# A change to a kernel

A Trainium2 kernel in Tile for eight cores. Each change is traced through the code before it is run; then its result is given, and at the end why.

## The inputs

From the reference program:

~~~python
D_MODEL = 1024
BATCH = 1
SEQ = 512
DEPTH = 2
HEAD_DIM = 64
MIX_WIDTH = D_MODEL
ATT_Q_HEADS = (MIX_WIDTH // 2) // HEAD_DIM
ATT_KV_HEADS = 2
ATT_GROUP = ATT_Q_HEADS // ATT_KV_HEADS
ATT_WIDTH = ATT_Q_HEADS * HEAD_DIM
ATT_KV_WIDTH = ATT_KV_HEADS * HEAD_DIM
WINDOW = 128
BLOCK = 128
RWKV_HEADS = (MIX_WIDTH // 4) // HEAD_DIM
RWKV_WIDTH = RWKV_HEADS * HEAD_DIM
DECAY_LORA = 64
ICLR_LORA = 64
GATE_LORA = 128
RWKV_GN_EPS = 64e-5
CONV_WIDTH = MIX_WIDTH - ATT_WIDTH - RWKV_WIDTH
CONV_K = 3
ATT_PROJ_WIDTH = ATT_WIDTH + 2 * ATT_KV_WIDTH
RWKV_SIZES = (RWKV_WIDTH, RWKV_WIDTH, RWKV_WIDTH, DECAY_LORA, ICLR_LORA, GATE_LORA)
RWKV_PROJ_WIDTH = 3 * RWKV_WIDTH + DECAY_LORA + ICLR_LORA + GATE_LORA
CONV_PROJ_WIDTH = 3 * CONV_WIDTH
PROJ_WIDTH = ATT_PROJ_WIDTH + RWKV_PROJ_WIDTH + CONV_PROJ_WIDTH
D_FF = 2816
N_MOD = 9
EPS = 1e-6
kernel_name = "hymba_style_hybrid_swa_rwkv7_shortconv_macaron_adaln"
_drawn_inputs = setup_float32
def setup_float32(seed: int = 0) -> dict:
    key = jax.random.key(0)
    ks = iter(jax.random.split(key, 32))
    nrm = lambda shape, s: jax.random.normal(next(ks), shape, jnp.float32) * s
    L, D = DEPTH, D_MODEL
    return {
        'x': nrm((BATCH, SEQ, D), 1.0),
        'c': nrm((BATCH, D), 1.0),
        'w_ada': nrm((L, D, N_MOD * D), 0.1 * D ** -0.5),
        'b_ada': nrm((L, N_MOD * D), 0.01),
        'g_ffn1': 1.0 + nrm((L, D), 0.05),
        'w_ffn1_in': nrm((L, D, 2 * D_FF), D ** -0.5),
        'w_ffn1_out': nrm((L, D_FF, D), D_FF ** -0.5),
        'g_mix': 1.0 + nrm((L, D), 0.05),
        'w_mix_in': nrm((L, D, PROJ_WIDTH), D ** -0.5),
        'w_mix_out': nrm((L, MIX_WIDTH, D), MIX_WIDTH ** -0.5),
        'att_q_gain': 1.0 + nrm((L, HEAD_DIM), 0.05),
        'att_k_gain': 1.0 + nrm((L, HEAD_DIM), 0.05),
        'att_sinks': nrm((L, ATT_Q_HEADS), 1.0),
        'rwkv_mu': jax.random.uniform(next(ks), (L, RWKV_PROJ_WIDTH), jnp.float32),
        'rwkv_w0': jax.random.uniform(next(ks), (L, RWKV_WIDTH), jnp.float32, -6.0, -1.0),
        'rwkv_w_w2': nrm((L, DECAY_LORA, RWKV_WIDTH), 0.1 * DECAY_LORA ** -0.5),
        'rwkv_a0': nrm((L, RWKV_WIDTH), 0.1),
        'rwkv_a_w2': nrm((L, ICLR_LORA, RWKV_WIDTH), 0.1 * ICLR_LORA ** -0.5),
        'rwkv_g_w2': nrm((L, GATE_LORA, RWKV_WIDTH), GATE_LORA ** -0.5),
        'rwkv_k_k': 1.0 + nrm((L, RWKV_WIDTH), 0.1),
        'rwkv_k_a': 1.0 + nrm((L, RWKV_WIDTH), 0.1),
        'rwkv_r_k': nrm((L, RWKV_HEADS, HEAD_DIM), 0.1),
        'rwkv_gn_w': 1.0 + nrm((L, RWKV_WIDTH), 0.05),
        'rwkv_gn_b': nrm((L, RWKV_WIDTH), 0.01),
        'conv_w': nrm((L, CONV_K, CONV_WIDTH), CONV_K ** -0.5),
        'g_ffn2': 1.0 + nrm((L, D), 0.05),
        'w_ffn2_in': nrm((L, D, 2 * D_FF), D ** -0.5),
        'w_ffn2_out': nrm((L, D_FF, D), D_FF ** -0.5),
    }
def setup_float32(seed=0):
    import zlib
    import numpy as np
    out = dict(_drawn_inputs(seed))
    spreads = {}
    factors = {'att_q_gain': 6.777,
     'att_k_gain': 7.327,
     'att_sinks': 12.419,
     'rwkv_w_w2': 8.0,
     'rwkv_a0': 3.526,
     'rwkv_a_w2': 3.645,
     'rwkv_gn_w': 3.338,
     'rwkv_gn_b': 8.0}
    for name, (base, spread) in spreads.items():
        noise = np.random.default_rng([zlib.crc32(name.encode()), seed]).standard_normal(out[name].shape)
        drawn = base * np.exp(spread * noise) if base else spread * noise
        out[name] = __import__('jax').numpy.asarray(drawn.astype(out[name].dtype))
    for name, factor in factors.items():
        out[name] = (out[name] * factor).astype(out[name].dtype)
    return out
def setup_inputs():
    return {k: jnp.asarray(v).astype(jnp.bfloat16) for k, v in setup_float32(0).items()}
~~~

## The kernel

This version passes the check below.

~~~python
from concourse import mybir
import concourse.bass as bass
from concourse.masks import make_identity
BF = mybir.dt.bfloat16
F32 = mybir.dt.float32
FH = mybir.dt.float16
I32 = mybir.dt.int32
ALU = mybir.AluOpType
AF = mybir.ActivationFunctionType
EPS = 1e-6
GN_EPS = 64e-5
NEG = -1e30
E05 = 0.6065306597126334
RSK, RS1, RS0 = 7.091169937227611, -3.334380736793054, 4.997306299611438
NP = 4
TOK = 512 // NP
OWN = TOK // 8
WB = 2
def input_shard_spec():
    return {}
def kernel(tc, ins, outs):
    nc = tc.nc
    V, S, T, Pl = nc.vector, nc.scalar, nc.tensor, nc.gpsimd
    r = nc.sync.partition_id()
    ra = nc.scalar.partition_id()
    head = r // 2
    kvh = r // 4
    oth = r + 1 - 2 * (r % 2)
    ds = bass.ds
    SYNC = mybir.DependencyInfo(mybir.DependencyClass.Sync, mybir.DependencyReason.DATA)
    hist = []
    small = []
    limit = [800000]
    def load(dst, src, nbytes, after=None):
        if not nbytes and after is None:
            nc.scalar.dma_start(dst, src)
            return
        i = nc.sync.dma_start(dst, src)
        for q in small[:2]:
            nc.sync.dma_start(*q)
        del small[:2]
        if after:
            tc.add_manual_dep(i.ins, after.ins.name, SYNC, reason="window")
        tot = 0
        for (j, b) in reversed(hist):
            tot += b
            if tot >= limit[0]:
                tc.add_manual_dep(i.ins, j.ins.name, SYNC, reason="pace")
                break
        hist.append((i, nbytes))
    import contextlib
    st = contextlib.ExitStack()
    with st, tc.block(name="body", schedule_with_timeline_sim=True):
        wp = st.enter_context(tc.sbuf_pool(name="wts", bufs=1))
        wp2 = st.enter_context(tc.sbuf_pool(name="wts2", bufs=2))
        cp = st.enter_context(tc.sbuf_pool(name="consts", bufs=1))
        wk = st.enter_context(tc.sbuf_pool(name="work", bufs=WB))
        ps2 = st.enter_context(tc.psum_pool(name="ps2", bufs=2))
        ps1 = st.enter_context(tc.psum_pool(name="ps1", bufs=1))
        def bank(tag, dt=F32, n=512):
            return (ps1 if tag in ("mm", "at") else ps2).tile([128, n], dt, name=tag)
        def wv(name, l):
            return ins[name][l].rearrange("(kt p) c -> p kt c", p=128)
        fin, fout, wmi, wmo = {}, {}, {}, {}
        def load_ffn_in(l, f, after=None):
            fin[l, f] = wp2.tile([128, 8, 704], BF, name="fin")
            wi = wv(f"w_ffn{f}_in", l)
            for k in range(2):
                for g in range(2):
                    load(fin[l, f][:, 4 * k:4 * k + 4, g * 352:(g + 1) * 352], wi[:, 4 * k:4 * k + 4, ds(r * 352 + g * 2816, 352)], 360448, after)
        def load_ffn_out(l, f, after=None):
            w = ins[f"w_ffn{f}_out"]
            fout[l, f] = wp2.tile([128, 3, 1024], BF, name="fout")
            for a in range(2):
                load(fout[l, f][:, a, :], w[l, ds(r * 352 + 128 * a, 128), :], 262144, after)
            Pl.memset(fout[l, f][0:32, 2, :], 0.0)
            load(fout[l, f][32:128, 2, :], w[l, ds(r * 352 + 256, 96), :], 196608, after)
        def load_mix(l, after=None):
            w = wmi[l] = wp.tile([128, 8, 736], BF, name=f"wmi{l}")
            s = wv("w_mix_in", l)
            def piece(dst, n, off):
                load(w[:, :, dst:dst + n], s[:, :, off if isinstance(off, slice) else ds(off, n)], 2048 * n * (2 if n < 256 else 1), after)
            piece(128, 64, head * 64 + 1024)
            piece(192, 64, head * 64 + 768)
            piece(256, 256, slice(1536, 1792))
            piece(512, 64, kvh * 64 + 640)
            piece(576, 32, r * 32 + 1280)
            piece(608, 32, oth * 32 + 1280)
            piece(0, 64, r * 64)
            piece(64, 64, kvh * 64 + 512)
            piece(640, 32, r * 32 + 1792)
            piece(672, 32, r * 32 + 2048)
            piece(704, 32, r * 32 + 2304)
            o = wmo[l] = wp.tile([128, 1024], BF, name=f"wmo{l}")
            load(o[0:64, :], ins["w_mix_out"][l, ds(r * 64, 64), :], 131072, after)
            load(o[64:96, :], ins["w_mix_out"][l, ds(r * 32 + 512, 32), :], 65536, after)
            load(o[96:128, :], ins["w_mix_out"][l, ds(r * 32 + 768, 32), :], 65536, after)
        vrow1 = cp.tile([128, 128], BF, name="vrow1")
        vrow2 = cp.tile([72, 128], BF, name="vrow2")
        vrow3 = cp.tile([32, 128], BF, name="vrow3")
        Pl.memset(vrow3[:], 0.0)
        kp = lambda ap: ap.rearrange("l (k p) -> (l k) p", p=128)
        warm = cp.tile([128, 1], F32, name="warm")
        V.memset(warm[:], 0.0)
        S.activation(warm[:], warm[:], AF.Tanh)
        crow = cp.tile([8, 128], BF, name="crow")
        nc.sync.dma_start(crow[:], kp(ins["c"][:, :]))
        wada = [wp.tile([128, 8, 1152], BF, name="wada")]
        for k in range(2):
            load(wada[0][:, 4 * k:4 * k + 4, 0:384], wv("w_ada", 0)[:, 4 * k:4 * k + 4, ds(r * 384, 384)], 393216)
        xo = wk.tile([128, 1024], BF, name="ho")
        for p in range(NP):
            load(xo[p * OWN:(p + 1) * OWN, :], ins["x"][0, ds(ra * OWN + p * TOK, OWN), :], 0)
        small.append((vrow1[0:8, :], kp(ins["c"][:, :])))
        small.append((vrow1[8:24, :], kp(ins["g_ffn1"][:, :])))
        small.append((vrow1[56:128, :], kp(ins["b_ada"][0:1, :])))
        small.append((vrow1[24:40, :], kp(ins["g_mix"][:, :])))
        small.append((vrow1[40:56, :], kp(ins["g_ffn2"][:, :])))
        mu = ins["rwkv_mu"]
        small.append((vrow3[0:2, 0:64], mu[:, ds(head * 64 + 256, 64)]))
        small.append((vrow3[0:2, 64:128], mu[:, ds(head * 64, 64)]))
        small.append((vrow3[2:4, :], mu[:, 768:896]))
        small.append((vrow3[4:6, :], mu[:, 896:1024]))
        small.append((vrow3[6:8, 64:96], mu[:, ds(r * 32 + 512, 32)]))
        small.append((vrow3[6:8, 96:128], mu[:, ds(oth * 32 + 512, 32)]))
        small.append((vrow3[8:10, 0:64], ins["rwkv_w0"][:, ds(head * 64, 64)]))
        small.append((vrow3[8:10, 64:128], ins["rwkv_a0"][:, ds(head * 64, 64)]))
        small.append((vrow3[10:12, 0:64], ins["rwkv_k_k"][:, ds(head * 64, 64)]))
        small.append((vrow3[12:14, 0:64], ins["rwkv_k_a"][:, ds(head * 64, 64)]))
        small.append((vrow3[14:16, 0:64], ins["rwkv_r_k"].rearrange("l h d -> l (h d)")[:, ds(head * 64, 64)]))
        small.append((vrow3[16:18, 0:32], ins["rwkv_gn_w"][:, ds(r * 32, 32)]))
        small.append((vrow3[18:20, 0:32], ins["rwkv_gn_b"][:, ds(r * 32, 32)]))
        small.append((vrow3[20:26, 0:32], ins["conv_w"].rearrange("l k c -> (l k) c")[:, ds(r * 32, 32)]))
        small.append((vrow3[26:28, 0:64], ins["att_q_gain"][:, :]))
        small.append((vrow3[28:30, 0:64], ins["att_k_gain"][:, :]))
        sinkb = cp.tile([128, 2], BF, name="sinkb")
        small.append((sinkb[:], ins["att_sinks"][:, ds(r, 1)].rearrange("l o -> o l").to_broadcast([128, 2])))
        w3 = cp.tile([128, 2, 128], BF, name="w3")
        V.memset(w3[:], 0.0)
        small.append((w3[0:64, :, 0:64], ins["rwkv_w_w2"].rearrange("l k c -> k l c")[:, :, ds(head * 64, 64)]))
        small.append((w3[64:128, :, 64:128], ins["rwkv_a_w2"].rearrange("l k c -> k l c")[:, :, ds(head * 64, 64)]))
        wg2 = cp.tile([128, 2, 32], BF, name="wg2")
        small.append((wg2[:], ins["rwkv_g_w2"].rearrange("l k c -> k l c")[:, :, ds(r * 32, 32)]))
        load_ffn_in(0, 1)
        load_ffn_out(0, 1)
        for k in range(4):
            load(wada[0][:, 2 * k:2 * k + 2, 384:1152], wv("w_ada", 0)[:, 2 * k:2 * k + 2, ds(r * 768 + 3072, 768)], 393216)
        load_mix(0)
        def load_later(after):
            load(vrow2[:], kp(ins["b_ada"][1:2, :]), 0, after)
            load_ffn_in(0, 2, after)
            load_ffn_out(0, 2, after)
            wada.append(wp.tile([128, 8, 1152], BF, name="wada"))
            for q in range(4):
                load(wada[1][:, 2 * q:2 * q + 2, :], wv("w_ada", 1)[:, 2 * q:2 * q + 2, ds(r * 1152, 1152)], 589824, after)
            load_ffn_in(1, 1, after)
            load_ffn_out(1, 1, after)
            load_mix(1, after)
        ident = cp.tile([128, 128], BF, name="ident")
        make_identity(nc, ident[:])
        identh = cp.tile([128, 128], FH, name="identh")
        V.tensor_copy(identh[:], ident[:])
        identf = cp.tile([128, 128], F32, name="identf")
        V.tensor_copy(identf[:], ident[:])
        nident = cp.tile([64, 64], BF, name="nident")
        V.tensor_scalar(nident[:], ident[0:64, 0:64], -1.0, None, op0=ALU.mult)
        onesD = cp.tile([128, 128], BF, name="onesD")
        V.memset(onesD[:], 1.0 / 1024.0)
        ones1 = cp.tile([128, 64], BF, name="ones1")
        V.memset(ones1[:], 1.0)
        onesf = cp.tile([128, 128], F32, name="onesf")
        V.memset(onesf[:], 1.0)
        blk2 = cp.tile([128, 2], BF, name="blk2")
        V.memset(blk2[:], 0.0)
        V.memset(blk2[0:64, 0:1], 1.0 / 64.0)
        V.memset(blk2[64:128, 1:2], 1.0 / 64.0)
        zcol = cp.tile([128, 4], F32, name="zcol")
        V.memset(zcol[:], 0.0)
        maskS = cp.tile([128, 256], BF, name="maskS")
        Pl.memset(maskS[:], 0.0)
        Pl.affine_select(out=maskS[:, 0:128], in_=maskS[:, 0:128], pattern=[[1, 128]], compare_op=ALU.is_gt,
                         fill=NEG, base=0, channel_multiplier=-1)
        Pl.affine_select(out=maskS[:, 128:256], in_=maskS[:, 128:256], pattern=[[-1, 128]], compare_op=ALU.is_ge,
                         fill=NEG, base=0, channel_multiplier=1)
        maskA = cp.tile([128, 256], F32, name="maskA")
        Pl.memset(maskA[:, 0:128], -1.0)
        Pl.memset(maskA[:, 128:256], 1.0)
        Pl.affine_select(out=maskA[:, 0:128], in_=maskA[:, 0:128], pattern=[[1, 128]], compare_op=ALU.is_gt,
                         fill=0.0, base=0, channel_multiplier=-1)
        Pl.affine_select(out=maskA[:, 128:256], in_=maskA[:, 128:256], pattern=[[1, 128]], compare_op=ALU.is_ge,
                         fill=0.0, base=0, channel_multiplier=-1)
        Pl.memset(maskA[0:64, 64:128], 0.0)
        Pl.memset(maskA[0:64, 192:256], 0.0)
        scm = cp.tile([64, 256], F32, name="scm")
        V.memset(scm[:], 1.0)
        for q in range(4):
            V.memset(scm[:, 64 * q:64 * q + 1], 0.0)
        bk2 = [cp.tile([128, 2, 2, 128], FH, name=f"bk2_{p}") for p in range(2)]
        for p in range(2):
            Pl.memset(bk2[p][:], 0.0)
        eps65 = cp.tile([64, 2, 4, 65], F32, name="eP65")
        V.memset(eps65[:], 1.0)
        mhalf = cp.tile([128, 1], F32, name="mhalf")
        V.memset(mhalf[:], -0.5)
        def rsqrt(x, shape, nm):
            sl = (slice(0, shape[0]),) + tuple(slice(0, s) for s in shape[1:])
            y = wk.tile([128] + shape[1:], F32, name=f"rsy_{nm}")[sl]
            t = wk.tile([128] + shape[1:], F32, name=f"rst_{nm}")[sl]
            if nm in ('g0', 'g1'):
                Pl.tensor_tensor(y, x, mhalf[sl[0]].to_broadcast(shape), op=ALU.pow)
                return y
            ti = wk.tile([128] + shape[1:], I32, name=f"rsi_{nm}")[sl]
            V.tensor_scalar(ti, x.bitcast(I32), 1, None, op0=ALU.arith_shift_right)
            V.tensor_scalar(y.bitcast(I32), ti, -1.0, 1597463007.0, op0=ALU.mult, op1=ALU.add)
            V.tensor_tensor(t, y, y, op=ALU.mult)
            V.tensor_tensor(t, t, x, op=ALU.mult)
            V.scalar_tensor_tensor(t, t, RS1, t, op0=ALU.add, op1=ALU.mult)
            V.scalar_tensor_tensor(y, t, RS0, y, op0=ALU.add, op1=ALU.mult)
            return y
        cT = cp.tile([128, 8], BF, name="cT")
        cth = cp.tile([128, 8], F32, name="cth")
        pcr = bank("at", BF, 1024)
        T.transpose(pcr[:, 0:8], crow[:], ident[0:8, 0:8])
        ccol = cp.tile([128, 8], F32, name="ccol")
        V.tensor_copy(ccol[:], pcr[:, 0:8])
        S.activation(cth[:], ccol[:], AF.Tanh, scale=0.5)
        V.scalar_tensor_tensor(cth[:], cth[:], 1.0, ccol[:], op0=ALU.add, op1=ALU.mult)
        V.tensor_scalar(cT[:], cth[:], 0.5, None, op0=ALU.mult)
        hres = [cp.tile([128, 8, OWN], F32, name=f"hres{p}") for p in range(NP)]
        px = bank("pj", BF, 1024)
        for kt in range(8):
            T.transpose(px[:, kt * 64:(kt + 1) * 64], xo[0:64, kt * 128:(kt + 1) * 128], ident[0:64, 0:64])
        xT = cp.tile([128, 8, 64], F32, name="xT")
        V.tensor_copy(xT[:].rearrange("p a b -> p (a b)"), px[:, 0:512])
        agb = [cp.tile([128, 8, 8, OWN], FH, name=f"agb{p}") for p in range(NP)]
        rsb = [cp.tile([128, 8, TOK], FH, name=f"rsb{p}") for p in range(NP)]
        snd = [cp.tile([128, 8, 8, OWN], FH, name=f"snd{p}") for p in range(NP)]
        hnb = [cp.tile([128, TOK], FH, name=f"hnb{p}") for p in range(NP)]
        mb = [cp.tile([128, 8, n], F32, name=f"mb{i}") for i, n in enumerate((3, 6, 9))]
        NS = 13 * NP + 3
        cc = st.enter_context(tc.collective(
            replica_groups=[list(range(8))],
            shared_outs=[t[:] for t in (*agb, *rsb, *mb)], sems=NS))
        sems = list(cc.sems)
        def gather(dst, src, pat="R p f -> S p R f"):
            s = sems.pop(0)
            n = cc.remote_dma_broadcast_einops(dst, src, remote_sem=s, repeat=pat)
            cc.wait_inc(s, n, acquire=[dst])
        def a2a(p):
            s = sems.pop(0)
            n = cc.remote_dma_broadcast_einops(rsb[p][:], snd[p][:].rearrange("p s a b -> p s (a b)"), remote_sem=s,
                                               rearrange="R p S f -> S p R f")
            cc.wait_inc(s, n, acquire=[rsb[p][:]])
        def ag(p):
            gather(agb[p][:].rearrange("p r a b -> p r (a b)"), hnb[p][:])
        def mod_part(l, c0, n, i):
            ps = bank("at")
            for j in range(n):
                for k in range(8):
                    T.matmul(ps[:, j:j + 1], wada[l][:, k, c0 + j * 128:c0 + (j + 1) * 128], cT[:, k:k + 1],
                             start=(k == 0), stop=(k == 7))
            ms = cp.tile([128, n], F32, name=f"ms{i}")
            V.tensor_copy(ms[:], ps[:, 0:n])
            gather(mb[i][:], ms[:])
        mods = {}
        def mod_cols(l, kind, m, sc, g):
            o = cp.tile([128, 8], F32, name=f"mod{l}_{m}")
            i, base = (2, 0) if l else ((0, 0) if m < 3 else (1, 24))
            src = mb[i][:].rearrange("p a b -> p (a b)")[:, m * 8 - base:m * 8 - base + 8]
            b = vT1[:, 56 + m * 8:64 + m * 8] if l == 0 else vT2[:, m * 8:m * 8 + 8]
            V.tensor_tensor(o[:], src, b, op=ALU.add)
            if kind == 1:
                V.scalar_tensor_tensor(o[:], o[:], 1.0, g, op0=ALU.add, op1=ALU.mult)
            if kind == 2:
                V.tensor_scalar(o[:], o[:], sc, sc, op0=ALU.mult, op1=ALU.add)
            mods[l, m] = o
        def mod_ready(l, ms):
            for m in ms:
                f = m // 3
                g = vT1[:, 8 + 16 * f + 8 * l:16 + 16 * f + 8 * l]
                mod_cols(l, m % 3, m, 1.0 if f == 1 else 0.25, g)
        def norm(p, l, f):
            G, Sh = mods[l, 3 * f + 1], mods[l, 3 * f]
            h = hres[p]
            sq = wk.tile([128, 8, OWN], BF, name="nsq")
            S.activation(sq[:], h[:], AF.Square)
            hg = wk.tile([128, 8, OWN], F32, name="nhg")
            V.tensor_tensor(hg[:], h[:], G[:].unsqueeze(2).to_broadcast([128, 8, OWN]), op=ALU.mult)
            ps = bank("mm")
            for kt in range(8):
                T.matmul(ps[:, 0:OWN], onesD[:], sq[:, kt, :], start=(kt == 0), stop=(kt == 7))
            x = wk.tile([128, OWN], F32, name="nx")
            V.tensor_scalar(x[:], ps[:, 0:OWN], EPS, RSK, op0=ALU.add, op1=ALU.mult)
            y = rsqrt(x[:], [128, OWN], "n")
            V.tensor_tensor(hg[:], hg[:], y.unsqueeze(1).to_broadcast([128, 8, OWN]), op=ALU.mult)
            V.tensor_tensor(hnb[p][:].rearrange("p (a b) -> p a b", b=OWN), hg[:],
                            Sh[:].unsqueeze(2).to_broadcast([128, 8, OWN]), op=ALU.add)
        def red(p, gate):
            ps = bank("mm")
            for R in range(8):
                T.matmul(ps[:, 0:TOK], ident[:], rsb[p][:, R, :], start=(R == 0), stop=(R == 7))
            t = wk.tile([128, 8, OWN], F32, name="redt")
            V.tensor_tensor(t[:], ps[:, 0:TOK].rearrange("p (a b) -> p a b", b=OWN),
                            gate[:].unsqueeze(2).to_broadcast([128, 8, OWN]), op=ALU.mult)
            V.tensor_tensor(hres[p][:], hres[p][:], t[:], op=ALU.add)
        def out_proj(p, mms, tag, split=False):
            for h in range(2):
                ps = bank(tag)
                for j in range(4):
                    kt = 4 * h + j
                    for i, (w, a) in enumerate(mms):
                        T.matmul(ps[:, j * TOK:(j + 1) * TOK], w[:, kt * 128:(kt + 1) * 128], a, start=(i == 0), stop=(i == len(mms) - 1))
                dst = snd[p][:, :, 4 * h:4 * h + 4, :].rearrange("p s k t -> p k s t")
                src = ps[:].rearrange("p (k s t) -> p k s t", s=8, t=OWN)
                if split and h:
                    V.tensor_copy(dst, src)
                else:
                    S.activation(dst, src, AF.Copy)
            a2a(p)
        def ffn(p, l, f, middle=None):
            wi, wo = fin[l, f], fout[l, f]
            tag = "rw1" if p % 2 and (f, p) != (2, 1) else "pj"
            pgu = [bank(tag), bank(tag)]
            for g in range(2):
                for m in range(3):
                    lo = g * 352 + (m * 128 if m < 2 else 224)
                    for kt in range(8):
                        last = T.matmul(pgu[g][:, m * TOK:(m + 1) * TOK].rearrange("p (s t) -> p s t", t=OWN),
                                        wi[:, kt, lo:lo + 128], agb[p][:, :, kt, :], start=(kt == 0), stop=(kt == 7))
            th = wk.tile([128, 3 * TOK], F32, name="fth")
            act = wk.tile([128, 3 * TOK], FH, name="fact")
            S.activation(th[:], pgu[0][:, 0:3 * TOK], AF.Tanh, scale=0.5)
            V.scalar_tensor_tensor(th[:], th[:], 1.0, pgu[0][:, 0:3 * TOK], op0=ALU.add, op1=ALU.mult)
            V.tensor_tensor(act[:], th[:], pgu[1][:, 0:3 * TOK], op=ALU.mult)
            if middle:
                middle(last)
            out_proj(p, [(wo[:, m, :], act[:, m * TOK:(m + 1) * TOK]) for m in range(3)], "rw0", split=(l == 1 and f == 2 and p == 3))
        carry, outs_mix, mixes, pins = {}, {}, {}, {}
        NOSYNC = mybir.DependencyInfo(mybir.DependencyClass.NoSync, mybir.DependencyReason.DATA)
        def mix(P, l, window=None):
            w = wmi[l]
            rw = f"rw{P}"
            c0 = 256 * P
            blk = lambda t, b: t[:, 128 * b:128 * b + 128]
            def proj(ps, p, lo, n):
                for kt in range(8):
                    o = T.matmul(ps[0:n].rearrange("p (s t) -> p s t", t=OWN), w[:, kt, lo:lo + n],
                                 agb[p][:, :, kt, :], start=(kt == 0), stop=(kt == 7))
                return o
            for b in range(2):
                pA = bank("pj")
                for i in (1, 0, 3, 2):
                    o = proj(pA[:, i * 128:(i + 1) * 128], 2 * P + b, (128, 256, 384, 512)[i], 128)
                S.activation(raw[:, :, 1 + c0 + 128 * b:129 + c0 + 128 * b], pA[:].rearrange("p (a t) -> p a t", t=128), AF.Copy)
            if window:
                window(o)
            m1 = bank("pj")
            m2 = bank("pj")
            for i, d in ((1, m1[:, 256:512]), (0, m1[:, 0:256]), (2, m2[:, 0:256])):
                T.matmul(d, dmu[:, l, i, 0, :], raw[:, i, 1 + c0:257 + c0], start=True, stop=False)
                T.matmul(d, dmu[:, l, i, 1, :], raw[:, i, c0:256 + c0], start=False, stop=True)
            for b in range(2):
                d, t0 = m2[:, 256 + 128 * b:384 + 128 * b], c0 + 128 * b
                T.matmul(d, raw[:, 3, 1 + t0:129 + t0], dmu[:, l, 3, 0, :], start=True, stop=False)
                T.matmul(d, raw[:, 3, t0:128 + t0], dmu[:, l, 3, 1, :], start=False, stop=True)
            P3 = wk.tile([128, 256], FH, name="P3")
            S.activation(P3[0:64, :], m1[0:64, 256:512], AF.Tanh)
            S.activation(P3[64:128, :], m1[64:128, 256:512], AF.Copy)
            kkc = vT3[0:64, 10 + l:11 + l]
            ps3 = bank(rw)
            T.matmul(ps3[:, 0:256], w3[:, l, :], P3[:], start=True, stop=True)
            th3 = wk.tile([128, 256], F32, name="th3")
            S.activation(th3[:], ps3[:, 0:256], AF.Tanh, scale=0.5, bias=hwa[:, l:l + 1])
            P2 = wk.tile([64, 2, 256], FH, name="P2")
            S.activation(P2[:, 0, :], m1[0:64, 0:256], AF.Copy)
            S.activation(P2[:, 1, :], m1[64:128, 0:256], AF.Copy)
            kr_, rr_ = P2[:, 0, :], P2[:, 1, :]
            sqk = wk.tile([64, 256], BF, name="sqk")
            S.activation(sqk[:], kr_, AF.Square, scale=kkc)
            for b in range(2):
                T.matmul(ps3[:, 256 + b:257 + b], blk(sqk, b), ones1[0:64, 0:1], start=True, stop=True)
            lw = wk.tile([64, 256], F32, name="lw")
            V.tensor_scalar(lw[:], th3[0:64, :], -0.5 * E05, -0.5 * E05, op0=ALU.mult, op1=ALU.add)
            cum = wk.tile([64, 256], F32, name="cum")
            V.tensor_tensor_scan(cum[:], scm[:], lw[:], 0.0, ALU.mult, ALU.add)
            ch = lambda t: t.rearrange("p (c t) -> p c t", t=64)
            eP = eps65[:, P]
            iP = wk.tile([64, 256], F32, name="iP")
            S.activation(iP[:], cum[:], AF.Exp, scale=-1.0)
            S.activation(eP[:, :, 1:65], ch(cum[:]), AF.Exp)
            ka = wk.tile([64, 2, 256], FH, name="ka")
            V.tensor_scalar(ka[:, 0, :], th3[64:128, :], hkk[:, l:l + 1], hkk[:, l:l + 1], op0=ALU.mult, op1=ALU.add)
            V.tensor_scalar(ka[:, 1, :], th3[64:128, :], hka[:, l:l + 1], oka[:, l:l + 1], op0=ALU.mult, op1=ALU.add)
            V.tensor_tensor(ka[:], ka[:], kr_.unsqueeze(1).to_broadcast([64, 2, 256]), op=ALU.mult)
            k2 = ka[:, 1, :]
            d2 = wk.tile([128, 2], F32, name="d2")
            V.tensor_scalar(d2[:], ps3[:, 256:258], 1e-24, None, op0=ALU.max)
            V.reciprocal(d2[:], d2[:])
            vtok = wk.tile([128, 2, 128], FH, name="vtok")
            S.activation(vtok[:].rearrange("p b c -> p (b c)"), m2[:, 256:512], AF.Copy)
            P4 = wk.tile([128, 256], FH, name="P4")
            S.activation(P4[:], m2[:, 0:256], AF.Tanh, scale=0.5)
            KR = wk.tile([64, 2, 256], BF, name="KR")
            BbKb = wk.tile([64, 2, 256], BF, name="BbKb")
            V.tensor_tensor(BbKb[:, 0, :], ka[:, 0, :], iP[:], op=ALU.mult)
            V.scalar_tensor_tensor(ch(KR[:, 0, :]), ch(kr_), kkc, eP[:, :, 0:64], op0=ALU.mult, op1=ALU.mult)
            V.tensor_tensor(BbKb[:, 1, :], ka[:, 1, :], iP[:], op=ALU.mult)
            psA = bank(rw)
            for a in range(2):
                for b in range(2):
                    T.matmul(psA[:, (2 * a + b) * 128:(2 * a + b + 1) * 128], blk(BbKb[:, a, :], b), blk(KR[:, 0, :], b),
                             start=True, stop=True)
            MS = wk.tile([128, 2, 2, 128], FH, name="MS")
            for b in range(2):
                V.scalar_tensor_tensor(MS[:, 0, b, :], psA[:, 128 * b:128 * b + 128], d2[:, b:b + 1], maskA[:, 0:128],
                                       op0=ALU.mult, op1=ALU.mult)
            V.tensor_tensor(MS[:, 1], psA[:, 256:512].rearrange("p (b c) -> p b c", c=128),
                            maskA[:, 0:128].unsqueeze(1).to_broadcast([128, 2, 128]), op=ALU.mult)
            V.tensor_tensor(ch(KR[:, 1, :]), ch(rr_), eP[:, :, 1:65], op=ALU.mult)
            rk = wk.tile([64, 256], FH, name="rk")
            Pl.tensor_tensor(rk[:], k2, rr_, op=ALU.mult)
            BK = wk.tile([64, 2, 4, 64], FH, name="BK")
            Pl.tensor_tensor(BK[:], BbKb[:].rearrange("p a (c t) -> p a c t", t=64),
                             eP[:, :, 64:65].unsqueeze(1).to_broadcast([64, 2, 4, 64]), op=ALU.mult)
            dP = wk.tile([64, 4, 64], F32, name="dP")
            pins[l, P] = Pl.tensor_tensor(dP[:], identf[0:64, 0:64].unsqueeze(1).to_broadcast([64, 4, 64]),
                             eP[:, :, 64:65].to_broadcast([64, 4, 64]), op=ALU.mult)
            pC = bank("pj")
            for b in range(2):
                proj(pC[:, 128 * b:128 * b + 128], 2 * P + b, 0, 128)
                o = proj(pC[:, 256 + 128 * b:384 + 128 * b], 2 * P + b, 640, 96)
            qk = wk.tile([128, 256], FH, name="qk")
            S.activation(qk[:], pC[:, 0:256], AF.Copy)
            csb = wk.tile([64, 256], FH, name="csb")
            S.activation(csb[:], pC[0:64, 256:512], AF.Copy)
            V.tensor_tensor(ubuf[:, 2 + c0:258 + c0], csb[32:64, :], pC[64:96, 256:512], op=ALU.mult)
            sqq = wk.tile([128, 256], BF, name="sqq")
            S.activation(sqq[:], qk[:], AF.Square)
            yall = wk.tile([128, 256], FH, name="yall")
            yield o
            kw = dict(skip_group_check=True)
            psm = bank("mm")
            T.matmul(psm[32:64, 256:512], dmu[:, l, 3, 0, 64:96], raw[:, 3, 1 + c0:257 + c0], start=True, stop=False, **kw)
            T.matmul(psm[32:64, 256:512], dmu[:, l, 3, 1, 64:96], raw[:, 3, c0:256 + c0], start=False, stop=True, **kw)
            for k in range(3):
                T.matmul(psm[0:32, 256:512], cwd[:, l, k, :], ubuf[:, c0 + k:c0 + k + 256], start=(k == 0), stop=(k == 2), **kw)
            T.matmul(psm[64:96, 0:256], wg2[:, l, :], P4[:], start=True, stop=True, **kw)
            T.matmul(psm[64:96, 256:512], rkm[:, l, :], rk[:], start=False, stop=True, **kw)
            gsb = wk.tile([32, 256], F32, name="gsb")
            S.activation(gsb[:], psm[64:96, 0:256], AF.Identity, scale=0.5, bias=hg2[:, l:l + 1])
            vf = wk.tile([32, 256], F32, name="vf")
            S.activation(vf[:], psm[32:64, 256:512], AF.Copy)
            bv = wk.tile([32, 256], F32, name="bv")
            V.tensor_tensor(bv[:], psm[64:96, 256:512], vf[:], op=ALU.mult)
            V.tensor_tensor(yall[96:128, :], psm[0:32, 256:512], csb[0:32, :], op=ALU.mult)
            yield o
            ptt = bank(rw, FH, 1024)
            for b in range(2):
                T.transpose(ptt[:, 128 * b:128 * b + 128], MS[:, 0, b, :], identh[:])
            N_ = wk.tile([128, 2, 128], FH, name="NN0")
            S.activation(N_[:].rearrange("p b c -> p (b c)"), ptt[:, 0:256], AF.Copy)
            X = bank(rw)
            for b in range(2):
                T.matmul(X[:, 128 * b:128 * b + 64], blk(KR[:, 0, :], b), nident[:], start=(b == 0), stop=True, skip_group_check=True)
                T.matmul(X[:, 128 * b + 64:128 * b + 128], MS[:, 1, b, :], vtok[:, b, 64:128], start=False, stop=True, skip_group_check=True)
            N0, N1 = [N_[:, b, :] for b in range(2)], [MS[:, 0, b, :] for b in range(2)]
            for j in range(6):
                if j < 5:
                    pN = bank(rw)
                    nn = wk.tile([128, 512], BF, name="NN")
                    for b in range(2):
                        T.matmul(pN[:, 256 + 128 * b:384 + 128 * b], N0[b], N1[b], start=True, stop=True)
                        if j < 4:
                            T.matmul(pN[:, 128 * b:128 * b + 128], N1[b], N0[b], start=True, stop=True)
                    lo_ = 0 if j < 4 else 256
                    S.activation(nn[:, lo_:512], pN[:, lo_:512], AF.Copy)
                xs = wk.tile([128, 256], BF, name="xs")
                V.tensor_copy(xs[:], X[:, 0:256])
                for b in range(2):
                    T.matmul(X[:, 128 * b:128 * b + 128], N1[b], blk(xs, b), start=False, stop=True, skip_group_check=True)
                N0, N1 = [blk(nn, b) for b in range(2)], [nn[:, 256 + 128 * b:384 + 128 * b] for b in range(2)]
            GH = wk.tile([128, 2, 128], FH, name="GH")
            for b in range(2):
                S.activation(GH[:, b, :], X[:, 128 * b:128 * b + 128], AF.Copy, scale=d2[:, b:b + 1])
            yield o
            pqk = bank("at")
            for b in range(2):
                T.matmul(pqk[:, 2 * b:2 * b + 2], blk(sqq, b), blk2[:], start=True, stop=True)
            stt = wk.tile([128, 4], F32, name="stt")
            V.tensor_scalar(stt[:], pqk[:, 0:4], EPS, RSK, op0=ALU.add, op1=ALU.mult)
            rs = rsqrt(stt[:], [128, 4], "s")
            rq8 = wk.tile([128, 4], F32, name="rq8")
            V.tensor_scalar(rq8[:], rs, 0.125, None, op0=ALU.mult)
            for b in range(2):
                dk = wk.tile([128, 128], FH, name="dk")
                V.tensor_scalar(dk[:], identh[:], rs[:, 2 * b + 1:2 * b + 2], None, op0=ALU.mult)
                T.matmul(pqk[64:128, 128 * b + 128:128 * b + 256], qkgB[:, l, :], dk[:], start=True, stop=True)
            kn = wk.tile([64, 256], FH, name="kn")
            V.tensor_tensor(kn[:], qk[64:128, :], pqk[64:128, 128:384], op=ALU.mult)
            psR = bank("at")
            for b in range(2):
                for a in range(2):
                    T.matmul(psR[:, (2 * a + b) * 128:(2 * a + b + 1) * 128], blk(BbKb[:, a, :], b), blk(KR[:, 1, :], b),
                             start=True, stop=True)
            MR = wk.tile([128, 2, 2, 128], FH, name="MR")
            V.tensor_tensor(MR[:].rearrange("p a b c -> p (a b) c"), psR[:].rearrange("p (a c) -> p a c", c=128),
                            maskA[:, 128:256].unsqueeze(1).to_broadcast([128, 4, 128]), op=ALU.mult)
            sc = bank("at")
            knp = [carry.get("kn"), kn[:, 0:128]]
            vtp = [carry.get("vtok"), vtok[:, 0, 0:64]]
            lo = [0 if P else 128, 0]
            for b in range(2):
                q, o_ = qk[0:64, 128 * b:128 * b + 128], 256 * b
                T.matmul(sc[:, o_ + lo[b]:o_ + 256], ident[:], maskS[:, lo[b]:256], start=True, stop=False)
                if lo[b] == 0:
                    T.matmul(sc[:, o_:o_ + 128], q, knp[b], start=False, stop=False)
                T.matmul(sc[:, o_ + 128:o_ + 256], q, kn[:, 128 * b:128 * b + 128], start=False, stop=True)
            nm = wk.tile([128, 2], F32, name="nm")
            if P:
                V.tensor_reduce(nm[:], sc[:].rearrange("p (b c) -> p b c", c=256), axis=mybir.AxisListType.X, op=ALU.max)
            else:
                for b in range(2):
                    V.tensor_reduce(nm[:, b:b + 1], sc[:, 256 * b + lo[b]:256 * b + 256], axis=mybir.AxisListType.X, op=ALU.max)
            V.tensor_tensor(nm[:], nm[:], rq8[:].rearrange("p (b j) -> p b j", j=2)[:, :, 0], op=ALU.mult)
            V.tensor_scalar(nm[:], nm[:], sinkf[:, l:l + 1], -1.0, op0=ALU.max, op1=ALU.mult)
            pr = wk.tile([128, 512], FH, name="pr")
            den = wk.tile([128, 2], F32, name="den")
            for b in range(2):
                sl = slice(256 * b + lo[b], 256 * b + 256)
                S.activation(pr[:, sl], sc[:, sl], AF.Exp, bias=nm[:, b:b + 1], scale=rq8[:, 2 * b:2 * b + 1], accum_out=den[:, b:b + 1])
            es = wk.tile([128, 2], F32, name="es")
            S.activation(es[:], nm[:], AF.Exp, bias=sinkf[:, l:l + 1])
            V.tensor_tensor(den[:], den[:], es[:], op=ALU.add)
            V.reciprocal(den[:], den[:])
            pTp = bank("at")
            for b in range(2):
                dn = wk.tile([128, 128], FH, name="dn")
                V.tensor_scalar(dn[:], identh[:], den[:, b:b + 1], None, op0=ALU.mult)
                for j in range(lo[b] // 128, 2):
                    c = 256 * b + 128 * j
                    T.matmul(pTp[:, c:c + 128], pr[:, c:c + 128], dn[:], start=True, stop=True)
            pT = wk.tile([128, 512], FH, name="pT")
            S.activation(pT[:, lo[0]:512], pTp[:, lo[0]:512], AF.Copy)
            psO = bank("at")
            kw = dict(skip_group_check=True)
            for b in range(2):
                o_ = psO[0:64, 128 * b:128 * b + 128]
                if lo[b] == 0:
                    T.matmul(o_, vtp[b], pT[:, 256 * b:256 * b + 128], start=True, stop=False)
                T.matmul(o_, vtok[:, b, 0:64], pT[:, 256 * b + 128:256 * b + 256], start=(lo[b] > 0), stop=True)
            S.activation(yall[0:64, :], psO[0:64, 0:256], AF.Copy)
            carry["kn"], carry["vtok"] = kn[:, 128:256], vtok[:, 1, 0:64]
            yield o
            pbk = bank(rw, FH, 1024)
            for b in range(2):
                for a in range(2):
                    T.transpose(pbk[:, 128 * b + 64 * a:128 * b + 64 * a + 64],
                                BK[:, a, 2 * b:2 * b + 2, :].rearrange("p c t -> p (c t)"), identh[0:64, 0:64])
            pbv = pbk[:, 0:256].rearrange("p (b k) -> p b k", k=128)
            S.activation(bk2[P][0:64, :, 0, :], pbv[0:64], AF.Copy)
            S.activation(bk2[P][64:128, :, 1, :], pbv[64:128], AF.Copy)
            yn = wk.tile([128, 2, 32], FH, name="yn")
            mv = wk.tile([128, 2, 2], F32, name="mv")
            xv = wk.tile([128, 2], F32, name="xv")
            Ys, ETs, Qps = [], [], []
            M = carry.get("M") if P else None
            for b in range(2):
                ps = bank(rw)
                Y, psE, psQ = ps[:, 0:64], ps[0:64, 64:192], ps[0:64, 192:320]
                psS = ps[0:64, 320:448]
                G_, H_ = GH[:, b, 0:64], GH[:, b, 64:128]
                vr, bk = vtok[:, b, 64:128], bk2[P][:, b]
                ncs = 1 if (P == 1 and b == 1) else 2
                T.matmul(Y, MR[:, 0, b, :], H_, start=True, stop=False, **kw)
                T.matmul(psE.rearrange("p (c k) -> p c k", k=64), G_, bk[:, :, 0:64], start=False, stop=True, **kw)
                T.matmul(psQ, G_, MR[:, 0, b, :], start=False, stop=True, **kw)
                for c in range(ncs):
                    o_ = psS[:, 64 * c:64 * c + 64]
                    T.matmul(o_, bk[:, c, 0:64], H_, start=False, stop=False, **kw)
                    T.matmul(o_, bk[:, c, 64:128], vr, start=False, stop=True, **kw)
                T.matmul(Y, MR[:, 1, b, :], vr, start=False, stop=True, **kw)
                ET = wk.tile([64, 2, 64], FH, name="ET")
                V.tensor_tensor(ET[:], psE.rearrange("p (c k) -> p c k", k=64), dP[:, 2 * b:2 * b + 2, :], op=ALU.add)
                Qp = wk.tile([64, 128], FH, name="Qp")
                V.tensor_tensor(Qp[:], psQ, blk(KR[:, 1, :], b), op=ALU.add)
                Ys.append((ps, psS, ncs))
                ETs.append(ET)
                Qps.append(Qp)
            for b in range(2):
                ps, psS, ncs = Ys[b]
                Ms = []
                for c in range(2):
                    Ms.append(M)
                    if c >= ncs:
                        break
                    o_ = psS[:, 64 * c:64 * c + 64]
                    if M is not None:
                        T.matmul(o_, ETs[b][:, c, :], M[:], start=False, stop=True, **kw)
                    M = wk.tile([64, 64], FH, name=f"M{2 * b + c}")
                    V.tensor_copy(M[:], o_)
                for c in range(2):
                    if Ms[c] is not None:
                        T.matmul(ps[64 * c:64 * c + 64, 0:64], Qps[b][:, 64 * c:64 * c + 64], Ms[c][:], start=False, stop=True, **kw)
                bst = wk.tile([128, 6], F32, name="bst")
                V.bn_stats(bst[:], ps[:, 0:64])
                V.bn_aggr(mv[:, b, :], bst[:])
            carry["M"] = M
            V.tensor_scalar(xv[:], mv[:, :, 1], GN_EPS, None, op0=ALU.add)
            rg = rsqrt(xv[:], [128, 2], f"g{P}")
            for b in range(2):
                V.tensor_scalar(yn[:, b, :], Ys[b][0][:, 0:32], mv[:, b, 0:1], rg[:, b:b + 1], op0=ALU.subtract, op1=ALU.mult)
            psT = bank(rw, FH, 1024)
            for b in range(2):
                T.transpose(psT[0:32, 128 * b:128 * b + 128], yn[:, b, :], identh[:])
            y1 = wk.tile([32, 256], F32, name="y1")
            V.scalar_tensor_tensor(y1[:], psT[0:32, 0:256], vT3[0:32, 16 + l:17 + l], bv[:], op0=ALU.mult, op1=ALU.add)
            V.scalar_tensor_tensor(yall[64:96, :], y1[:], vT3[0:32, 18 + l:19 + l], gsb[:], op0=ALU.add, op1=ALU.mult)
            for b in range(2):
                outs_mix[l, 2 * P + b] = (wmo[l][:], blk(yall, b))
            yield o
        mod_part(0, 0, 3, 0)
        sq0 = cp.tile([128, 8, 64], BF, name="sq0")
        S.activation(sq0[:].rearrange("p a b -> p (a b)"), px[:, 0:512], AF.Square)
        ps = bank("mm")
        for kt in range(8):
            T.matmul(ps[:, 0:64], onesD[:], sq0[:, kt, :], start=(kt == 0), stop=(kt == 7))
        x0 = cp.tile([128, 64], F32, name="x0")
        V.tensor_scalar(x0[:], ps[:, 0:64], EPS, RSK, op0=ALU.add, op1=ALU.mult)
        y0 = rsqrt(x0[:], [128, 64], "0")
        vT1 = cp.tile([128, 128], F32, name="vT1")
        pt = bank("at", BF, 1024)
        T.transpose(pt[:, 0:128], vrow1[:], ident[:])
        V.tensor_copy(vT1[:], pt[:, 0:128])
        mod_ready(0, (0, 1, 2))
        G0, S0 = mods[0, 1], mods[0, 0]
        hg0 = cp.tile([128, 8, 64], F32, name="hg0")
        V.tensor_tensor(hg0[:], xT[:], G0[:].unsqueeze(2).to_broadcast([128, 8, 64]), op=ALU.mult)
        for p in range(NP):
            sl = slice(p * OWN, (p + 1) * OWN)
            V.tensor_tensor(hg0[:, :, sl], hg0[:, :, sl], y0[:, sl].unsqueeze(1).to_broadcast([128, 8, OWN]), op=ALU.mult)
            V.tensor_tensor(hnb[p][:].rearrange("p (a b) -> p a b", b=OWN), hg0[:, :, sl],
                            S0[:].unsqueeze(2).to_broadcast([128, 8, OWN]), op=ALU.add)
            ag(p)
        for p in range(NP):
            Pl.tensor_copy(hres[p][:], xT[:, :, p * OWN:(p + 1) * OWN])
        vT3 = cp.tile([128, 32], F32, name="vT3")
        omu = cp.tile([128, 8], F32, name="omu")
        hwa = cp.tile([128, 2], F32, name="hwa")
        hka = cp.tile([64, 2], F32, name="hka")
        hkk = cp.tile([64, 2], F32, name="hkk")
        oka = cp.tile([64, 2], F32, name="oka")
        qkg = cp.tile([64, 2], F32, name="qkg")
        rkm = cp.tile([64, 2, 32], FH, name="rkm")
        sinkf = cp.tile([128, 2], F32, name="sinkf")
        def small_consts():
            pt3 = bank("at", BF, 1024)
            T.transpose(pt3[:, 0:32], vrow3[:], ident[0:32, 0:32])
            V.tensor_copy(vT3[:], pt3[:, 0:32])
            V.tensor_scalar(omu[:], vT3[:, 0:8], -1.0, 1.0, op0=ALU.mult, op1=ALU.add)
            V.tensor_scalar(hwa[:], vT3[:, 8:10], 0.5, None, op0=ALU.mult)
            V.tensor_scalar(hkk[:], vT3[0:64, 10:12], 0.5, None, op0=ALU.mult)
            V.tensor_scalar(hka[:], vT3[0:64, 12:14], 0.5, None, op0=ALU.mult)
            V.tensor_scalar(oka[:], vT3[0:64, 12:14], -0.5, 1.0, op0=ALU.mult, op1=ALU.add)
            V.tensor_tensor(qkg[:], vT3[0:64, 26:28], vT3[0:64, 28:30], op=ALU.mult)
            V.tensor_tensor(rkm[:], onesf[0:64, 0:64].rearrange("p (l c) -> p l c", c=32), vT3[0:64, 14:16].unsqueeze(2).to_broadcast([64, 2, 32]), op=ALU.mult)
            tc.keep_in_program_order(V.tensor_copy(sinkf[:], sinkb[:]))
        dmu = cp.tile([128, 2, 4, 2, 128], FH, name="dmu")
        cwd = cp.tile([32, 2, 3, 32], FH, name="cwd")
        qkgB = cp.tile([128, 2, 64], FH, name="qkgB")
        hg2 = cp.tile([32, 2], F32, name="hg2")
        raw = cp.tile([128, 4, 513], FH, name="raw")
        Pl.memset(raw[:, :, 0:1], 0.0)
        ubuf = cp.tile([32, 514], FH, name="ubuf")
        Pl.memset(ubuf[:, 0:2], 0.0)
        def mix_consts(l):
            for i in range(4):
                S.activation(dmu[:, l, i, 0, :], identh[:], AF.Copy, scale=omu[:, 2 * i + l:2 * i + l + 1])
                S.activation(dmu[:, l, i, 1, :], identh[:], AF.Copy, scale=vT3[:, 2 * i + l:2 * i + l + 1])
            for k in range(3):
                V.tensor_scalar(cwd[:, l, k, :], identh[0:32, 0:32], vT3[0:32, 20 + 3 * l + k:21 + 3 * l + k], None, op0=ALU.mult)
            dq = cp.tile([64, 64], F32, name=f"dq{l}")
            V.tensor_scalar(dq[:], identf[0:64, 0:64], qkg[:, l:l + 1], None, op0=ALU.mult)
            pk = bank("at")
            T.matmul(pk[:, 0:64], onesf[0:64, :], dq[:], start=True, stop=True)
            T.matmul(pk[0:32, 64:65], wg2[:, l, :], ones1[:, 0:1], start=True, stop=True)
            V.tensor_copy(qkgB[:, l, :], pk[:, 0:64])
            V.tensor_scalar(hg2[:, l:l + 1], pk[0:32, 64:65], 0.5, None, op0=ALU.mult)
        vT2 = cp.tile([128, 72], F32, name="vT2")
        stages = []
        for l in range(2):
            for f in range(3):
                stages.append((l, f))
        def reduce_next(i, p):
            l, f = stages[i]
            red(p, mods[l, 3 * f + 2])
            if i < 5:
                norm(p, *stages[i + 1])
                return
            V.tensor_copy(hnb[p][:].bitcast(BF), hres[p][:].rearrange("p a b -> p (a b)"))
        def gather_next(i, p):
            if i < 5:
                ag(p)
                return
            hb, ab = hnb[p][:].bitcast(BF), agb[p][:].bitcast(BF)
            gather(ab, hb.rearrange("p (k t) -> p k t", t=OWN), "R p k t -> S p k R t")
        def finish(p):
            ab = agb[p][:].bitcast(BF)
            po = bank(f"rw{p % 2}", BF, 1024)
            for kt in range(8):
                T.transpose(po[:, kt * 128:(kt + 1) * 128], ab[:, kt, :, :].rearrange("p r t -> p (r t)"), ident[:])
            ho = wk.tile([128, 1024], BF, name="ho")
            V.tensor_copy(ho[:, 0:512], po[:, 0:512])
            S.activation(ho[:, 512:1024], po[:, 512:1024], AF.Copy)
            nc.sync.dma_start(outs[0][0, p * TOK:(p + 1) * TOK, :], ho[:])
        def rest_of_mods(last):
            with tc.issue_after(last.ins):
                mod_part(0, 384, 6, 1)
                mod_ready(0, range(3, 9))
        def mix_setup(last):
            with tc.issue_after(last.ins):
                small_consts()
                mix_consts(0)
        def both(last):
            rest_of_mods(last)
            mix_setup(last)
        def mods1(last):
            with tc.issue_after(last.ins):
                pt2 = bank("at", BF, 1024)
                T.transpose(pt2[:, 0:72], vrow2[:], ident[0:72, 0:72])
                V.tensor_copy(vT2[:], pt2[:, 0:72])
                mod_part(1, 0, 9, 2)
                mod_ready(1, range(9))
        def window1(o):
            load_ffn_in(1, 2, o)
            load_ffn_out(1, 2, o)
        middle = {(0, 1): both, (2, 0): lambda o: mix_consts(1)}
        prog = "C00 C01 R00 C02 R01 C03 R02 R03 C10 D10 D10 D10 D10 O10 O11 M00 C12 D12 D12 D12 D12 R10 R11 O12 O13 R12 R13  C20 C21 R20 C22 R21 C23 R22 C30 R23 C31 R30 C32 R31 C33 R32 R33 C40 D40 D40 D40 D40 O40 O41 C42 D42 D42 D42 D42 R40 R41 O42 O43 R42 R43  C50 C51 R50 C52 R51 C53 R52 F50 F51 R53 F52 F53"
        for ev in prog.split():
            i, p = int(ev[1]), int(ev[2])
            l, f = stages[i]
            if ev[0] == "O":
                out_proj(p, [outs_mix[l, p]], f"rw{p // 2}")
                if p == 0 and (l, 1) in pins:
                    tc.add_manual_dep(cc.last_trigger.ins, pins[l, 1].ins.name, NOSYNC, reason="queue")
            elif ev[0] == "F":
                finish(p)
            elif ev[0] in "RN":
                with tc.high_priority() if f != 1 else contextlib.nullcontext():
                    reduce_next(i, p)
                if ev[0] == "R":
                    gather_next(i, p)
            elif ev[0] == "G":
                gather_next(i, p)
            elif ev[0] == "D":
                next(mixes[i, p])
            elif ev[0] == "M":
                mods1(o)
            elif f == 1:
                steps = mix(p // 2, l, None if p else (load_later, window1)[l])
                o = next(steps)
                mixes[i, p] = steps
            else:
                ffn(p, l, 1 if f == 0 else 2, middle.get((i, p)))
~~~

## The check

Each version is built for the chip and then run in the instruction-level simulator with its race detector on. The run must end, and the outputs must be finite and agree with the reference within bounds. A version can fail by a data race, a semaphore race, a deadlock, NaN or inf, wrong values, a read of memory that it has not written, or a refusal by the build. The simulator fills memory that was never written with NaN and refuses most reads of bytes that still belong to an earlier tile. Tile gives a tile its slot at its first write; tiles of one tag take their slots in the order in which the code first writes them, while other ready work may be reordered; a deadlock over slots is found when the kernel is built.

## Change 1, to the kernel above

~~~diff
--- before.py
+++ after.py
@@ -109,8 +109,7 @@
         for k in range(2):
             load(wada[0][:, 4 * k:4 * k + 4, 0:384], wv("w_ada", 0)[:, 4 * k:4 * k + 4, ds(r * 384, 384)], 393216)
         xo = wk.tile([128, 1024], BF, name="ho")
-        for p in range(NP):
-            load(xo[p * OWN:(p + 1) * OWN, :], ins["x"][0, ds(ra * OWN + p * TOK, OWN), :], 0)
+        load(xo[0:64, :].rearrange("(p t) d -> p t d", p=NP), ins["x"][0].rearrange("(p q) d -> p q d", p=NP)[:, ds(ra * OWN, OWN), :], 0)
         small.append((vrow1[0:8, :], kp(ins["c"][:, :])))
         small.append((vrow1[8:24, :], kp(ins["g_ffn1"][:, :])))
         small.append((vrow1[56:128, :], kp(ins["b_ada"][0:1, :])))
@@ -206,7 +205,7 @@
             sl = (slice(0, shape[0]),) + tuple(slice(0, s) for s in shape[1:])
             y = wk.tile([128] + shape[1:], F32, name=f"rsy_{nm}")[sl]
             t = wk.tile([128] + shape[1:], F32, name=f"rst_{nm}")[sl]
-            if nm in ('g0', 'g1'):
+            if nm in ('g0',):
                 Pl.tensor_tensor(y, x, mhalf[sl[0]].to_broadcast(shape), op=ALU.pow)
                 return y
             ti = wk.tile([128] + shape[1:], I32, name=f"rsi_{nm}")[sl]
@@ -605,7 +604,7 @@
                 V.bn_stats(bst[:], ps[:, 0:64])
                 V.bn_aggr(mv[:, b, :], bst[:])
             carry["M"] = M
-            V.tensor_scalar(xv[:], mv[:, :, 1], GN_EPS, None, op0=ALU.add)
+            V.tensor_scalar(xv[:], mv[:, :, 1], GN_EPS, *((RSK,) if P else (None,)), op0=ALU.add, **(dict(op1=ALU.mult) if P else {}))
             rg = rsqrt(xv[:], [128, 2], f"g{P}")
             for b in range(2):
                 V.tensor_scalar(yn[:, b, :], Ys[b][0][:, 0:32], mv[:, b, 0:1], rg[:, b:b + 1], op0=ALU.subtract, op1=ALU.mult)
~~~

### Trace

1. Hunks in order.
 - `xo` load: four scalar-queue DMAs of [16, 1024] become one, with destination `xo[0:64, :].rearrange("(p t) d -> p t d", p=NP)` and a rearranged slice of `x` as source. Tag `ho`, pool `work`.
 - `rsqrt`: `'g1'` leaves the GpSimd `pow` branch and takes the VectorE bit-shift branch. Tags `rst_g1` and `rsi_g1`, [128, 2].
 - `xv`: for P = 1 it gains a second scalar `RSK` with `op1=ALU.mult`.

2. Source of the load. `ins["x"][0]` is [512, 1024]; `"(p q) d -> p q d"` with p = 4 gives q = 128. The slice `[:, ds(ra * OWN, OWN), :]` with OWN = 16 names token 128p + 16·ra + t. The old line named `ra * OWN + p * TOK` + t with TOK = 128. For ra = 0, p = 0 that is 0 to 15; for ra = 3, p = 2, 304 to 319; for ra = 7, p = 3, 496 to 511. The two agree, and the last token is in range. Each contiguous run is at least 1024 elements.

3. Queue of the load. `nbytes` is 0 and `after` is None, so `load` returns after `nc.scalar.dma_start(dst, src)`. The offset register `ra` comes from `nc.scalar.partition_id()`, the same engine. There is no cast (bf16 to bf16), so a scalar DMA is legal. `hist` and `small` are untouched, as before.

4. Destination of the load. `xo` has a row of 1024 bf16, 2048 bytes. The view has steps [16 rows, 4], [1 row, 16], [1, 1024]. Question: does the middle dimension reach partitions 16p + 1 to 16p + 15? The Trainium skill's page on DMA says that an SBUF-side pattern whose non-leading dimension steps whole partitions builds and runs but mis-addresses: the partition comes from dim 0 only, and later steps stay inside that partition's row. It exempts a destination walked through a shape register; here the register sits only in the source's start offset.

5. By that rule, with p = 0: t = 0 fills the row at partition 0; t = 1 goes 2048 bytes further in the same partition, past the end of `xo`; t = 7 goes 14336 bytes further; t = 15 goes 30720 bytes further. With p = 2 the partition is 32, and with p = 3 it is 48, with the same offsets. Only the t = 0 rows can land inside `xo`; fifteen of sixteen runs land in whatever follows in the partition.

6. Who else writes partitions 1 to 15 of `xo`? No memset of `xo` is printed, and the four row loads are removed. The first reader is `T.transpose(px[:, kt * 64:(kt + 1) * 64], xo[0:64, kt * 128:(kt + 1) * 128], ident[0:64, 0:64])`, kt = 0 to 7, over all 64 partitions. Sixty of them hold no written data. `xT`, `sq0` and each `hres[p]` come from `px`. If instead an access is bounded against its tensor, t = 1 is already outside it. Under flat indexing, rows 0 to 63 would all be filled; the kernel's lines do not settle how the simulator addresses.

7. `rsqrt` for g1. `y` and `t` were already named; `ti` is new, and `t` now gets its first write from `V.tensor_tensor(t, y, y, op=ALU.mult)`. `ti` is written by the shift before the multiply-add reads it, and `y` before `t`. All are SBUF [128, 2] tiles on VectorE. Every tag is used once per P = 1 mix, two layers, two slots each. The added bytes per partition are tiny.

8. Scaling. The polynomial expects x·RSK, as `norm` and `stt` supply it. For P = 1, `*((RSK,))` and `op1=ALU.mult` give (var + GN_EPS)·RSK. For P = 0, `None` and no `op1` leave var + GN_EPS for `pow` with −0.5. Flag and branch match: `f"g{P}"` is `g1` exactly when RSK is applied. Variance plus 64e-5 is positive, so the shift acts on positive bits.

9. `rg` feeds `yn` as pointer scalars `rg[:, b:b + 1]`, fp32 as before. One engine hop to GpSimd disappears for P = 1, and Tile orders the VectorE chain that replaces it. These two hunks close.

10. Forecast: the merged load decides. By the skill's rule the transpose meets unwritten partitions 1 to 15 on every schedule, or the stray rows are refused as out of bounds, both before any output. Overwritten neighbours would be a later fault. The remaining chance of a pass rests on flat addressing in the simulator.

Verdict before the run: it reads memory that it has not written, or goes out of bounds (chance of passing: 30 in 100).

### Result

The version read memory that it had not written, or went out of bounds.

~~~text
concourse.bass_interp.WorkerFailure: Worker process crashed during simulation: 1 (exit code 1), 2 (exit code 1), 3 (exit code 1), 4 (exit code 1), 5 (exit code 1), 6 (exit code 1), 7 (exit code 1), 8 (exit code 1)
Worker 1 raised ValueError: ho_129: access pattern [[16384, 4], [1, 16384]] at element offset 0, with 2-byte elements, spans bytes [0, 32768) of each partition, counted from the tensor's first byte there, but the tensor's bytes there are [0, 2048). On trn2 a run past the end does not wrap into the next partition: it lands on whatever is allocated after the tensor in the same one. Keep the access inside the tensor, or allocate one tensor that covers the whole range
(The other workers' errors are in this exception's `raised`, and on stderr.)
~~~

## Why change 1 failed

Another version passed the same check. Against the failing version:

~~~diff
--- before.py
+++ after.py
@@ -105,11 +105,13 @@
         S.activation(warm[:], warm[:], AF.Tanh)
         crow = cp.tile([8, 128], BF, name="crow")
         nc.sync.dma_start(crow[:], kp(ins["c"][:, :]))
+        xo = wk.tile([128, 1024], BF, name="ho")
+        for p in range(NP):
+            e, c = (nc.sync, r) if p < 2 else (nc.scalar, ra)
+            e.dma_start(xo[p * OWN:(p + 1) * OWN, :], ins["x"][0, ds(c * OWN + p * TOK, OWN), :])
         wada = [wp.tile([128, 8, 1152], BF, name="wada")]
         for k in range(2):
             load(wada[0][:, 4 * k:4 * k + 4, 0:384], wv("w_ada", 0)[:, 4 * k:4 * k + 4, ds(r * 384, 384)], 393216)
-        xo = wk.tile([128, 1024], BF, name="ho")
-        load(xo[0:64, :].rearrange("(p t) d -> p t d", p=NP), ins["x"][0].rearrange("(p q) d -> p q d", p=NP)[:, ds(ra * OWN, OWN), :], 0)
         small.append((vrow1[0:8, :], kp(ins["c"][:, :])))
         small.append((vrow1[8:24, :], kp(ins["g_ffn1"][:, :])))
         small.append((vrow1[56:128, :], kp(ins["b_ada"][0:1, :])))
~~~

The fault is the merged load's destination, `xo[0:64, :].rearrange("(p t) d -> p t d", p=NP)`. On a row of 1024 bf16 this is p with step 16 rows (16384 elements, count 4), then t and d, which fuse into one run of 16 × 1024 = 16384 elements. The message prints exactly that: `[[16384, 4], [1, 16384]]`. Partitions come from the first dimension alone, so each of the four partitions gets a run of 16384 × 2 = 32768 bytes, while the tensor owns [0, 2048) there. All eight workers stop on an error; worker 1's is printed, and it names `ho`, the name given to `xo`.

The rule stands in the message and in the Trainium skill's page on DMA: an SBUF-side pattern that runs past its tensor inside a partition does not wrap into the next one.

The repair drops that view and issues four DMAs whose destinations are `xo[p * OWN:(p + 1) * OWN, :]`, so dim 0 steps one row over 16 partitions and each run is 2048 bytes. That cures the fault. Splitting them over `nc.sync` and `nc.scalar`, and moving them earlier, is not what removes it.

A run on a chip would go wrong too (not run): the skill page reports such a DMA building, running and landing in unrelated SBUF bytes, and `px` would be transposed from unwritten rows.

The trace in hindsight. The forecast was right. Step 4 decided it by asking whether t reaches partitions, and step 5 followed it: t = 1 starts 2048 bytes on, t = 15 at 30720, and 30720 + 2048 = 32768 matches the message's span. The result settles step 6's doubt, "the kernel's lines do not settle how the simulator addresses": the access is bounded against the tensor's bytes in each partition, so the bounds branch happened and the transpose of unwritten rows was not what was reported. Step 6's count of sixty unwritten partitions of 64 holds. The `rsqrt` and `xv` hunks, closed in steps 7 to 9, are not among the repair's printed lines and this run stopped without testing them.

To carry over. When several row-block DMAs are merged into one through a rearranged SBUF view, check that only the first dimension of the SBUF side steps partitions and that the remaining run fits the tensor's row.
